# A change to a kernel

A Trainium2 kernel in raw Bass. Each change is traced through the code before it is run; then its result is given, and at the end why.

## The inputs

From the reference program:

~~~python
D_MODEL = 1024
BATCH = 1
SEQ = 1024
DEPTH = 2
DEC_BATCH = 8
DEC_SEQ = 8
PAST_LEN = 256
PAGE_SIZE = 128
MI_HEADS = 4
MI_DQK = 64
MI_DV = 128
MI_CHUNK = 64
GD_HEADS = 4
GD_DK = 128
GD_DV = 128
GD_CONV = 4
GD_CHUNK = 64
NSA_HEADS = 8
NSA_KV_HEADS = 2
HEAD_DIM = 64
CMP_BLOCK = 32
CMP_STRIDE = CMP_BLOCK // 2
CMP_HIDDEN = 256
SEL_BLOCK = 64
SEL_TOPN = 16
WINDOW = 512
FORCE_SCORE = 1e4
FOX_HEADS = 8
Q_BLOCK = 128
N_BUCKETS = 32
MAX_DISTANCE = 128
D_FF = 4 * D_MODEL
EPS = 1e-6
NEG_BIG = -1e30
N_EVEN = (DEPTH + 1) // 2
N_ODD = DEPTH // 2
MI_QKW = MI_HEADS * MI_DQK
MI_VW = MI_HEADS * MI_DV
GD_KW = GD_HEADS * GD_DK
GD_VW = GD_HEADS * GD_DV
GD_CONV_CH = 2 * GD_KW + GD_VW
EVEN_SPLITS = (MI_QKW, MI_QKW, MI_VW, MI_VW, MI_HEADS, MI_HEADS,
               GD_KW, GD_KW, GD_VW, GD_VW, GD_HEADS, GD_HEADS)
EVEN_MIX = MI_VW + GD_VW
NSA_KVW = NSA_KV_HEADS * HEAD_DIM
ODD_MIX = (NSA_HEADS + FOX_HEADS) * HEAD_DIM
kernel_name = 'hybrid_mlstm_gdn_nsa_fox_step'
~~~

The reference program's inputs, by name, type and shape:

~~~text
x_prompt: float32 [1, 1024, 1024]
x_sample: float32 [8, 8, 1024]
state_mlstm_c: float32 [1, 8, 4, 64, 128]
state_mlstm_n: float32 [1, 8, 4, 64]
state_mlstm_m: float32 [1, 8, 4]
state_gdn_s: float32 [1, 8, 4, 128, 128]
state_gdn_conv: float32 [1, 8, 3, 1536]
cache_nsa_kv: float32 [1, 20, 128, 4, 2, 64]
state_nsa_win: float32 [1, 8, 256, 2, 2, 64]
cache_fox_kv: float32 [1, 20, 128, 2, 8, 64]
cache_fox_logf: float32 [1, 20, 128, 8]
page_table: int32 [8, 2]
norm_mix: float32 [2, 1024]
norm_mlp: float32 [2, 1024]
norm_final: float32 [1024]
w_up: float32 [2, 1024, 4096]
w_down: float32 [2, 4096, 1024]
w_in_even: float32 [1, 1024, 3600]
w_out_even: float32 [1, 1024, 1024]
mi_b_i: float32 [1, 4]
mi_b_f: float32 [1, 4]
mi_norm: float32 [1, 512]
gd_conv_w: float32 [1, 4, 1536]
gd_a_log: float32 [1, 4]
gd_dt_bias: float32 [1, 4]
gd_norm: float32 [1, 128]
w_in_odd: float32 [1, 1024, 2848]
w_out_odd: float32 [1, 1024, 1024]
nsa_cmp_pos: float32 [1, 2, 32, 64]
nsa_cmp_w1: float32 [1, 2, 2048, 256]
nsa_cmp_w2: float32 [1, 2, 256, 64]
fox_b_f: float32 [1, 8]
rel_bias: float32 [32, 8]
~~~

## The kernel

This version passes the check below. Parts that the changes do not touch are left out, as marked.

~~~python
from contextlib import ExitStack, contextmanager
import numpy as np
import concourse.bass as bass
from concourse import mybir
F32 = mybir.dt.float32
F32R = mybir.dt.float32r
I32 = mybir.dt.int32
ALU = mybir.AluOpType
ACT = mybir.ActivationFunctionType
AX = mybir.AxisListType.X
P = 128
DM = 1024
KT = DM // P
# ... lines 14 to 18 left out
TP = 3 * CH
# ... lines 20 to 31 left out
        self.sem, self.values, self.count, self.first = handle, values, 0, not values
        self.seen = {}
    def mark(self, name, by=1):
        assert name not in self.seen, name
        self.count += by
        self.seen[name] = self.count
        return by
    def at(self, name):
        return 1 if self.first else self.values[name]
class Program:
# ... lines 42 to 44 left out
    def stage(self, name, steps=(), sems=()):
        nc = self.nc
        all_ = {}
        for s in steps:
            all_[s] = Steps(nc.alloc_semaphore(name=f"{name}_{s}"), self.values.get((name, s), {}))
        for s in sems:
            all_[s] = nc.alloc_semaphore(name=f"{name}_{s}")
        with nc.Block(no_gpsimd_drain=False) as block:
            yield block, all_
        for s in steps:
            self.found[(name, s)] = all_[s].seen
        nc.clear_and_free_semaphores([v.sem if isinstance(v, Steps) else v for v in all_.values()])
        nc.all_engine_barrier()
# ... lines 58 to 72 left out
def bank(ps, n):
    return ps[:, 512 * n:512 * (n + 1)]
ROUNDED = {}
def two_ways(nc, c, name, shape):
    with nc.sbuf_tensor(name + "_r32", shape, F32R) as rounded:
        ROUNDED[name] = rounded
    return c.enter_context(nc.sbuf_tensor(name, shape, F32))
# ... lines 80 to 112 stand in the diff
def first_load(sp, s, W, tiles):
    sp.dma_start(W["raw"][:, 0], weight_rows(tiles[0])).then_inc(s["first_raw"], 16)
def first_split(nc, pool, s, W):
    raw, half, one = W["raw"], W["half"], W["ones"][:].unsqueeze(1).to_broadcast([P, KT, P])
    pool.wait_ge(s["first_raw"], 16)
    nc.gpsimd.tensor_tensor(r32(half[0][:, 0]), raw[:, 0], one, ALU.mult).then_inc(s["first_high"], 1)
# ... lines 119 to 129 stand in the diff
        sums, row8, row_end = bank(ps, 7)[:, 0:NC + 1], ps[:, 3072:4096], bank(ps, 2)[:, CH:CH + TP - NPROMPT]
        width = [min(P, TP - P * i) for i in range(NC + 1)]
        def need(e, who, name):
            e.wait_ge(on[who].sem, on[who].at(name))
        @block.sync
        def _(sp):
            def put(n):
# ... lines 137 to 142 stand in the diff
                sp.dma_start(raw[:, g % 2], weight_rows(tiles[g])).then_inc(s[f"w{g % 2}"], 16)
                if g == 1:
                    for copy in arrive:
                        sp.dma_start(*copy).then_inc(s["arrive"], 16)
                if g == 3:
                    for copy in leave:
                        sp.dma_start(*copy).then_inc(s["leave"], 16)
                put(g - 4)
            if following:
                sp.wait_ge(s["split"], total)
                first_load(sp, s, W, following)
            for n in range(max(0, total - 4), total):
                put(n)
            if leave:
                sp.wait_ge(s["leave"], 16 * len(leave))
            if store:
# ... lines 159 to 164 stand in the diff
                if g >= 2:
                    pool.wait_ge(pe_.sem, pe_.at(("product", g - 2)))
                nc.gpsimd.tensor_tensor(r32(half[0][:, g % 2]), raw[:, g % 2], one, ALU.mult).then_inc(s["high"], 1)
                pool.wait_ge(s["high"], g)
                nc.gpsimd.tensor_tensor(r32(half[1][:, g % 2]), raw[:, g % 2], r32(half[0][:, g % 2]), ALU.subtract) \
                    .then_inc(s["split"], 1)
            if following:
                pool.wait_ge(pe_.sem, pe_.at(("product", total - 2)))
                first_split(nc, pool, s, W)
        @block.tensor
        def _(pe):
            def token_sums(squares):
                for i in range(NC + 1):
                    mm = pe.matmul(sums[0:width[i], i:i + 1], squares[:, P * i:P * i + width[i]], W["ones"][:, 0:1], start=True, stop=True)
                mm.then_inc(pe_.sem, pe_.mark("sums"))
            if norm and norm["total"] is not None:
                token_sums(norm["total"])
            for n, t in enumerate(tiles):
                pe.wait_ge(s["split"], n + 1)
                if n >= 2:
                    j = tiles[n - 2].get("release", len(tiles[n - 2]["steps"]) - 1)
                    need(pe, tiles[n - 2]["steps"][j][0], (n - 2, j))
                for k in range(KT):
                    if k in t.get("need", {}):
# ... lines 189 to 194 stand in the diff
                            mm = pe.matmul(view[n % 2][:, c, :], r32(half[a][:, n % 2, k, :]),
                                           r32(t["x"][b][:, k, CH * c:CH * (c + 1)]),
                                           start=(k == 0 and (a, b) == HALVES[0]), stop=(k == KT - 1 and (a, b) == HALVES[-1]))
                mm.then_inc(pe_.sem, pe_.mark(("product", n)))
                if norm and n == 0:
                    need(pe, "dve", "diag")
                    for i in range(NC + 1):
                        dst = row8[:, P * i:P * i + P] if i < NC else row_end
                        mm = pe.matmul(dst, W["ones"][0:width[i]], norm["diag"][0:width[i], i, 0:width[i]], start=True, stop=True)
                    mm.then_inc(pe_.sem, pe_.mark("spread"))
        def steps_of(who, e, E):
            for n, t in enumerate(tiles):
                for j, (eng, f, *after) in enumerate(t["steps"]):
                    if eng != who:
                        continue
                    if j == 0:
                        e.wait_ge(pe_.sem, pe_.at(("product", n)))
                        if norm and n == 0:
                            need(e, "act", "row")
                    for m, i in (after[0] if after else [(n, j - 1)]) if j else []:
                        need(e, tiles[m]["steps"][i][0], (m, i))
                    if store and n in store and j == len(t["steps"]) - 1:
                        e.wait_ge(s["stored"], 16 * (n + 1 - min(store)))
                    f(E, view[n % 2]).then_inc(on[who].sem, on[who].mark((n, j)))
        @block.scalar
        def _(act):
            if norm:
                if norm["total"] is not None:
                    need(act, "dve", "mean")
                    nc.scalar.activation(norm["r"], norm["r"], ACT.Sqrt).then_inc(act_.sem, act_.mark("root"))
# ... lines 225 to 230 stand in the diff
            V = nc.vector
            if norm:
                r = norm["r"]
                def low(k):
                    out, x, g, hi = norm["lows"][k]
                    V.scalar_tensor_tensor(out=r32(out), in0=x, scalar=g, in1=r32(hi), op0=ALU.mult, op1=ALU.subtract) \
                        .then_inc(dve_.sem, dve_.mark(("norm_low", k)))
                lows = list(range(len(norm["lows"])))
                if norm["total"] is not None:
                    V.memset(r, 1.0).then_inc(dve_.sem, dve_.mark("r"))
                    for k in lows[0:2]:
                        low(k)
# ... lines 243 to 245 left out
                    for k in lows[2:4]:
                        low(k)
                    need(dve, "act", "root")
                    V.reciprocal(r, r).then_inc(dve_.sem, dve_.mark("rstd"))
                    need(dve, "dve", "rstd")
                    lows = lows[4:]
                V.tensor_tensor(norm["diag"], norm["ident"][:].unsqueeze(1).to_broadcast([P, NC + 1, P]),
# ... lines 253 to 258 stand in the diff
def token_means(V, dve_, r, sums):
    V.tensor_scalar(r[:, 0:NC], sums[:, 0:NC], 1.0 / DM, EPS, ALU.mult, ALU.add).then_inc(dve_.sem, dve_.mark("mean0"))
    w = TP - NPROMPT
    V.tensor_scalar(r[0:w, NC:NC + 1], sums[0:w, NC:NC + 1], 1.0 / DM, EPS, ALU.mult, ALU.add).then_inc(dve_.sem, dve_.mark("mean"))
def v3(ap):
    return ap.rearrange("p (c n) -> p c n", n=CH)
def token_rows(i):
    return P if i < NC else NS
def load_x(pr, I, xT, hn, plain, xin, junk, state, hist, wcol, identr, gcol, rstd, ident, ps, following):
    nc = pr.nc
    hist_in, wrow = state[0:24, 0:1536], state[0:4, 1536:3072]
    with ExitStack() as c:
        with pr.stage("loadx", steps=["pe", "act", "dve", "pool"], sems=["x0", "x1", "pad", "state"] + FIRST) as (block, s):
# ... lines 272 to 277 left out
            def _(sp):
                for i in range(NC + 1):
                    if i >= 2:
                        sp.wait_ge(pe_.sem, pe_.at(("turned", i - 2)))
                        sp.wait_ge(act_.sem, act_.at(("square", i - 2)))
                    src = I["x_prompt"][0, P * i:P * (i + 1), :] if i < NC else \
                        I["x_sample"].rearrange("b t d -> (b t) d")
                    sp.dma_start(xin[0:token_rows(i), i % 2, :], src).then_inc(s[f"x{i % 2}"], 16)
                    if i == 4:
                        sp.dma_start(hist_in, I["state_gdn_conv"][0].rearrange("b j c -> (b j) c")).then_inc(s["state"], 16)
                        sp.dma_start(wrow, I["gd_conv_w"][0]).then_inc(s["state"], 16)
                first_load(sp, s, *following)
            @block.tensor
            def _(pe):
                for i in range(NC + 1):
# ... lines 293 to 297 left out
                    for k in range(KT):
# ... lines 299 to 309 left out
            def _(pool):
                nc.gpsimd.memset(plain[:, :, TOK:TP], 0.0).then_inc(s["pad"], 1)
                pool.wait_ge(s["pad"], 1)
                for i in range(NC + 1):
                    pool.wait_ge(act_.sem, act_.at(("high", i, 0)))
                    nc.gpsimd.tensor_tensor(r32(xT[:, 0:4, wide(i)]), xT[:, 0:4, wide(i)], r32(hn[:, 0:4, wide(i)]), ALU.subtract) \
                        .then_inc(pool_.sem, pool_.mark(("low", i)))
                    pool.wait_ge(pool_.sem, pool_.at(("low", i)))
                first_split(nc, pool, s, following[0])
            @block.scalar
            def _(act):
                def step(name, ins):
                    ins.then_inc(act_.sem, act_.mark(name))
                for i in range(NC + 1):
# ... lines 324 to 331 left out
                    step(("plain", i), nc.scalar.activation(plain[:, 0:4, P * i:P * i + r], turned(i, 0), ACT.Copy))
                    for j in (0, 1):
                        act.wait_ge(dve_.sem, dve_.at(("scaled", i, j)))
                        w = slice(4 * j, 4 * j + 4)
                        step(("high", i, j), nc.scalar.activation(r32(hn[:, w, wide(i)]), xT[:, w, wide(i)], ACT.Copy))
# ... lines 337 to 339 left out
            def _(dve):
# ... lines 341 to 346 left out
                def lower(i):
                    dve.wait_ge(act_.sem, act_.at(("high", i, 1)))
                    step(("low", i), V.tensor_tensor(r32(xT[:, 4:8, wide(i)]), xT[:, 4:8, wide(i)], r32(hn[:, 4:8, wide(i)]), ALU.subtract))
# ... lines 350 to 366 left out
def mlstm(pr, I, O, C, Z, GC, RT, arena, ps):
    nc = pr.nc
    with ExitStack() as c:
# ... lines 370 to 383 left out
        with pr.stage("mlstm", steps=["pe", "act", "dve"], sems=["ld", "st"]) as (block, s):
# ... lines 385 to 417 left out
                def need(st, name):
                    pe.wait_ge(st.sem, st.at(name))
# ... lines 420 to 482 left out
            def _(act):
                def need(st, name):
                    act.wait_ge(st.sem, st.at(name))
                for i in range(NC + 1):
# ... lines 487 to 499 left out
                    nc.scalar.activation(vt[0:r, :, 0:P], CU[0:r], ACT.Copy).then_inc(act_.sem, act_.mark(("vt", i)))
                    need(pe_, ("EB", i))
                    nc.scalar.activation(eb[:, :, 0:r], EB[:, :, 0:r], ACT.Copy).then_inc(act_.sem, act_.mark(("eb", i)))
# ... lines 503 to 509 left out
                def need(st, name):
                    dve.wait_ge(st.sem, st.at(name))
# ... lines 512 to 591 left out
def deltanet(pr, I, O, C, Z, GC, RT, beta_rows, bufs, ps):
# ... lines 593 to 598 left out
    S = long([P, 2, 4, P])
# ... lines 600 to 609 left out
    U, V, VT = (early([P, 32, 32]) for n in range(3))
# ... lines 611 to 642 left out
    with pr.stage("delta", steps=["pe", "act", "dve", "pool"], sems=["state", "beta", "low", "lower", "inverse"] + [f"x{i}" for i in range(NC)] + ["out"]) as (block, s):
        pe_, act_, dve_, pool_ = s["pe"], s["act"], s["dve"], s["pool"]
        @block.sync
        def _(sp):
            sp.dma_start(beta, beta_rows[:, 0:NPROMPT].rearrange("h (c t) -> h c t", t=32)).then_inc(s["beta"], 16)
            sp.dma_start(Sb, I["state_gdn_s"][0].rearrange("b h k v -> k (b h) v")).then_inc(s["state"], 16)
            for i in range(NC):
                sp.wait_ge(dve_.sem, dve_.at(("mt", i)))
                for b in range(4):
                    w = slice(32 * b, 32 * b + 32)
                    sp.dma_start(LOW[:, i, w, :].rearrange("h p t -> p h t"), mt[w, i, :, w]).then_inc(s["low"], 16)
            sp.wait_ge(s["low"], 16 * 4 * NC)
# ... lines 655 to 665 left out
            sp.wait_ge(dve_.sem, dve_.at(("S", NC - 1)))
# ... lines 667 to 669 left out
        def _(pe):
            def need(st, name):
                pe.wait_ge(st.sem, st.at(name))
            def done(mm_, name):
# ... lines 674 to 825 left out
        def _(act):
            A = nc.scalar
            def need(st, name):
                act.wait_ge(st.sem, st.at(name))
            def step(name, ins):
                ins.then_inc(act_.sem, act_.mark(name))
            def prepare(i):
                r, k = token_rows(i), order.index(i)
                D, E = dtile(i), etile(i)
# ... lines 835 to 887 left out
            def need(st, name):
                pool.wait_ge(st.sem, st.at(name))
# ... lines 890 to 940 left out
            def need(st, name):
                dve.wait_ge(st.sem, st.at(name))
# ... lines 943 to 960 left out
                    step(("last", i), V_.tensor_copy(elast[:, i].rearrange("p (h o) -> p h o", o=1), etile(i)[:, :, P - 1:P]))
# ... lines 962 to 1018 left out
                    step(("S", i), V_.tensor_copy(S[:, 1], SU))
# ... lines 1020 to 1031 left out
def layer0_products(pr, I, O, C, hn, low, Z, zg, GC, RT, row, rstd, W, conv_state, gate_tile, G, beta_rows, saved, room, ps):
# ... lines 1033 to 1035 left out
    xs, last, lastT = room([P, 2, NB, 11]), room([P, 12, 27]), room([27, 512])
# ... lines 1037 to 1066 left out
    with pr.stage("products", steps=["pe", "act", "dve", "pool"],
                  sems=["w0", "w1", "high", "split", "small", "keep", "saved", "beta", "st", "G0", "G1"]) as (block, s):
        pe_, act_, dve_, pool_ = s["pe"], s["act"], s["dve"], s["pool"]
# ... lines 1070 to 1075 left out
        def _(sp):
            sp.wait_ge(pool_.sem, pool_.at("gate_zero"))
            for q, c0 in enumerate([1536, 1540, 3592, 3596]):
                sp.dma_start(raw[:, 1, :, 32 * q:32 * q + 4], w[:, c0:c0 + 4].rearrange("(k p) m -> p k m", p=P),
                             allow_slow_non_contiguous=True).then_inc(s["w1"], 16)
            def weights(g):
                sp.wait_ge(s["split"], g - 1)
                sp.dma_start(raw[:, g % 2], w[:, column(g):column(g) + P].rearrange("(k p) m -> p k m", p=P)).then_inc(s[f"w{g % 2}"], 16)
            weights(2)
            sp.dma_start(saved, Z[:, 12:20, :].rearrange("p k t -> p (k t)")).then_inc(s["saved"], 16)
# ... lines 1086 to 1119 left out
        def _(pool):
# ... lines 1121 to 1127 left out
            pool.sem_inc(s["split"], 1)
            for g in range(1, total):
# ... lines 1130 to 1132 left out
                G_.tensor_tensor(r32(half[0][:, g % 2]), raw[:, g % 2], one, ALU.mult).then_inc(s["high"], 1)
                pool.wait_ge(s["high"], g)
                G_.tensor_tensor(r32(half[1][:, g % 2]), raw[:, g % 2], r32(half[0][:, g % 2]), ALU.subtract).then_inc(s["split"], 1)
        @block.tensor
        def _(pe):
            claimed = []
            def need(st, name):
                pe.wait_ge(st.sem, st.at(name))
# ... lines 1141 to 1147 left out
            def product(g):
                acc = claim(("product", g))
                pe.wait_ge(s["split"], g + 1)
# ... lines 1151 to 1173 left out
                mm.then_inc(pe_.sem, pe_.mark(("last", q)))
# ... lines 1175 to 1208 left out
        def _(act):
# ... lines 1210 to 1212 left out
            def need(st, name):
                act.wait_ge(st.sem, st.at(name))
# ... lines 1215 to 1217 left out
            def log_terms():
# ... lines 1219 to 1226 left out
                act.wait_ge(s["saved"], 16)
# ... lines 1228 to 1263 left out
        def _(dve):
# ... lines 1265 to 1267 left out
            def need(st, name):
                dve.wait_ge(st.sem, st.at(name))
# ... lines 1270 to 1287 left out
            def gates_2():
                dve.wait_ge(s["saved"], 16)
# ... lines 1290 to 1298 left out
                step("sp", V.scalar_tensor_tensor(out=R["g"], in0=R["g"], scalar=0.0, in1=R["t2"], op0=ALU.max, op1=ALU.add))
# ... lines 1300 to 1401 left out
def head_norms(pr, I, Z, which, G, gates, arena, W, following, ps):
# ... lines 1403 to 1405 left out
    with pr.stage("headnorm", steps=["pe", "act", "dve", "pool"], sems=["ld", "gates"] + FIRST) as (block, s):
        pe_, act_, dve_, pool_ = s["pe"], s["act"], s["dve"], s["pool"]
        sets = [ps[:, 1536 * k:1536 * (k + 1)].rearrange("p (c n) -> p c n", n=512)[:, :, 0:CH] for k in (0, 1)]
        @block.sync
        def _(sp):
            sp.dma_start(sumsel, I["c_sumsel"][:, 1]).then_inc(s["ld"], 16)
            sp.dma_start(rowsel, I["c_rowsel"]).then_inc(s["ld"], 16)
            sp.dma_start(eps, I["c_epsrow"][1]).then_inc(s["ld"], 16)
            sp.dma_start(gam[:, 0:4], I["mi_norm"][0].rearrange("(h v) -> v h", v=P), allow_slow_non_contiguous=True).then_inc(s["ld"], 16)
            sp.dma_start(gam[:, 4:5], I["gd_norm"].rearrange("a v -> v a")).then_inc(s["ld"], 16)
            first_load(sp, s, W, following)
            sp.dma_start(gates, G.rearrange("j p t -> p j t")).then_inc(s["gates"], 16)
        @block.gpsimd
        def _(pool):
            first_split(nc, pool, s, W)
            for j in range(8):
                pool.wait_ge(act_.sem, act_.at(("high", j)))
                z = Z[:, which[j], :]
                nc.gpsimd.tensor_tensor(r32(z), z, r32(Z[:, 8 + j, :]), ALU.subtract).then_inc(pool_.sem, pool_.mark(("low", j)))
                pool.wait_ge(pool_.sem, pool_.at(("low", j)))
        @block.scalar
        def _(act):
            for j in range(8):
                if j >= 2:
                    act.wait_ge(pe_.sem, pe_.at(("sum", j - 2)))
                nc.scalar.activation(sq[:, j % 2, :], Z[:, which[j], :], ACT.Square).then_inc(act_.sem, act_.mark(("sq", j)))
            act.wait_ge(dve_.sem, dve_.at("mean"))
            nc.scalar.activation(rows, rows, ACT.Sqrt).then_inc(act_.sem, act_.mark("root"))
            for j in range(8):
                act.wait_ge(dve_.sem, dve_.at(("gated", j)))
                nc.scalar.activation(r32(Z[:, 8 + j, :]), Z[:, which[j], :], ACT.Copy).then_inc(act_.sem, act_.mark(("high", j)))
# ... lines 1437 to 1466 left out
def residual_tiles(ws, x, xT, first, total=None, squares=None, high=None, low=None, gcols=None, rounded=True, need={}):
    tiles = []
# ... lines 1469 to 1482 left out
        steps = [("dve", add)]
# ... lines 1484 to 1490 left out
        tiles.append(dict(w=ws(n), x=x, steps=steps, release=0, need=need if n == 0 else {}))
    return tiles
def mlp(I, layer, xT, x, u, row, **ending):
    wu, wd = I["w_up"][layer], I["w_down"][layer]
    tiles = []
    for i in range(DFF // DM):
        for n in range(8):
# ... lines 1498 to 1501 left out
            def high(e, acc, n=n):
                return e.activation(r32(u[0][:, n, :]), u[1][:, n, :], ACT.Copy)
            def low(e, acc, n=n):
# ... lines 1505 to 1507 left out
        last = i == DFF // DM - 1
# ... lines 1509 to 1513 left out
        self.z, self.which = z, which
# ... lines 1515 to 1517 left out
def layer0(pr, I, O, Cc, xT, hn, wslots, row, rstd, gcols, ps):
    nc = pr.nc
    flat = xT[:].rearrange("p k t -> p (k t)")
    which = [4, 5, 6, 7, 16, 17, 18, 19]
    half = [wslots[:, 0:2], wslots[:, 2:4]]
    w = I["w_in_even"][0]
    saved = nc.dram_tensor("x_saved", [P, KT * TP], F32).ap()
    G = nc.dram_tensor("gate_tiles", [8, P, TP], F32).ap()
    beta_rows = nc.dram_tensor("beta_rows", [4, TP], F32).ap()
    with ExitStack() as c:
# ... lines 1528 to 1533 left out
        with ExitStack() as c2:
            W = {"raw": c2.enter_context(nc.sbuf_tensor("raw0", [P, 2, KT, P], F32)), "half": half, "ones": Cc["ones"]}
            small, gate_tile, identr = (c2.enter_context(nc.sbuf_tensor("small0", [P, 1500], F32)), two_ways(nc, c2, "gate_tile", [P, TP]),
# ... lines 1537 to 1573 left out
def panel_split(nc, pool, sem, done, panel, n, x):
# ... lines 1575 to 1577 left out
    src, one = panel["raw"][:, x], panel["ones"][:].unsqueeze(1).unsqueeze(1).to_broadcast([P, 4, blocks, P])
    hi, lo = (h[:, 4 * x:4 * x + 4] for h in panel["half"][n % 2])
# ... lines 1580 to 1584 left out
def token_major(pr, I, O, W, xs, panel, total, rstd, stage_buf, gates, ones, ps):
    nc = pr.nc
    units = [(n, i) for n in range(4) for i in range(NC + 1)]
    NSL = 4
    with pr.stage("tokmajor", steps=["pe", "act", "dve"],
                  sems=["w0", "w1", "first0", "first1", "halves", "gs", "hist"] + [f"out{k}" for k in range(NSL)]) as (block, s):
        pe_, act_, dve_ = s["pe"], s["act"], s["dve"]
# ... lines 1592 to 1603 left out
        def _(pool):
            for n in (1, 2, 3):
                for x in (0, 1):
                    pool.wait_ge(s[f"w{x}"], landed[n])
                    if n >= 2:
                        pool.wait_ge(pe_.sem, pe_.at((n - 2, NC)))
                    panel_split(nc, pool, s["halves"], 4 * (n - 1) + 2 * x, panel, n, x)
# ... lines 1611 to 1617 left out
                sp.wait_ge(dve_.sem, dve_.at(("first_low", x)))
# ... lines 1619 to 1663 left out
                        pe.wait_ge(dve_.sem, dve_.at(("first_low", k // 4)))
# ... lines 1665 to 1690 left out
        def _(act):
            for x in (0, 1):
                act.wait_ge(s[f"first{x}"], 16)
                src, hl = firsts(x)
                nc.scalar.activation(hl[0], src, ACT.Copy).then_inc(act_.sem, act_.mark(("first_high", x)))
            act.wait_ge(dve_.sem, dve_.at("mean"))
            nc.scalar.activation(rstd, rstd, ACT.Sqrt).then_inc(act_.sem, act_.mark("root"))
            act.wait_ge(dve_.sem, dve_.at("rstd"))
            half(act, act_, 0)
            act.wait_ge(dve_.sem, dve_.at(("read", 2 * NC + 1)))
            act.wait_ge(act_.sem, act_.at(("read", 2 * NC)))
            nc.scalar.activation(gates[:, :, 0:24], gates[:, :, 0:24], ACT.Sigmoid).then_inc(act_.sem, act_.mark("gates"))
# ... lines 1703 to 1711 left out
                dve.wait_ge(act_.sem, act_.at(("first_high", x)))
                src, hl = firsts(x)
                nc.vector.tensor_tensor(hl[1], src, hl[0], ALU.subtract).then_inc(dve_.sem, dve_.mark(("first_low", x)))
# ... lines 1715 to 1728 left out
        pe_, act_, dve_ = s["pe"], s["act"], s["dve"]
# ... lines 1730 to 1751 left out
        def _(pool):
            first_split(nc, pool, s, following[0])
        @block.tensor
        def _(pe):
            pe.wait_ge(dve_.sem, dve_.at("LT"))
            for i in range(NC):
                t = pe.transpose(ps[0:8, P * i:P * (i + 1)], LT[:, i, :], C["ident"][:])
            t.then_inc(pe_.sem, pe_.mark("lf"))
            pe.wait_ge(s["pages"], 16 * 2 * NB)
            for g in range(2):
                t = pe.transpose(bank(ps, 4)[0:NS, P * g:P * (g + 1)], L[:, g].rearrange("p b h -> p (b h)"), C["ident"][:])
            t.then_inc(pe_.sem, pe_.mark("past"))
        @block.scalar
        def _(act):
            act.wait_ge(dve_.sem, dve_.at("z"))
            nc.scalar.activation(e, z, ACT.Abs).then_inc(act_.sem, act_.mark("abs"))
            act.wait_ge(act_.sem, act_.at("abs"))
            nc.scalar.activation(e, e, ACT.Exp, scale=-1.0).then_inc(act_.sem, act_.mark("exp"))
            act.wait_ge(act_.sem, act_.at("exp"))
            nc.scalar.activation(e, e, ACT.Ln, bias=1.0).then_inc(act_.sem, act_.mark("l1"))
# ... lines 1772 to 1776 left out
            def need(name):
                dve.wait_ge(dve_.sem, dve_.at(name))
# ... lines 1779 to 1792 left out
def bias_tables(pr, I, C, foxsel, B, Bc, Bs, Bcs, BT, BcT, relx, oh, rev, arena, ps):
# ... lines 1794 to 1798 left out
    with pr.stage("bias", steps=["pe", "act", "dve"], sems=["ld", "rows", "byd", "windows", "bydT", "windowsT", "foxsel"]) as (block, s):
        pe_, act_, dve_ = s["pe"], s["act"], s["dve"]
# ... lines 1801 to 1846 left out
        def _(dve):
# ... lines 1848 to 1864 left out
            nc.vector.tensor_tensor(r32(BcT[32:48, :]), turned, r32(BcT[0:16, :]), ALU.subtract).then_inc(dve_.sem, dve_.mark("BcT_low"))
# ... lines 1866 to 1871 left out
def compress(pr, I, O, C, W, kcD, kcS, vcP, vcS, arena, ps):
    nc = pr.nc
    X = [arena([P, 3072]) for _ in range(2)]
    w1 = [arena([P, 16, 256]) for _ in range(2)]
    w2 = [arena([P, 2, P]) for _ in range(2)]
    pos = [arena([P, 16]) for _ in range(2)]
    NSL = 4
# ... lines 1879 to 1883 left out
    with pr.stage("compress", steps=["pe", "act", "dve"], sems=["w"] + [f"t{k}" for k in range(NSL)]) as (block, s):
        pe_, act_, dve_ = s["pe"], s["act"], s["dve"]
# ... lines 1886 to 1903 left out
            def need(st, name):
                pe.wait_ge(st.sem, st.at(name))
# ... lines 1906 to 1950 left out
        def _(act):
            for kv in range(2):
                act.dma_start(w1[kv], I["nsa_cmp_w1"][0, kv].rearrange("(a q) m -> q a m", q=P)).then_inc(s["w"], 16)
# ... lines 1954 to 1989 left out
def fox_attention(pr, I, O, C, T, mix, two, rest, ps):
# ... lines 1991 to 1995 left out
    V, prob, mixq = rest([P, NC, 4, 3 * HD]), rest([P, 3, 512]), rest([P, NC, 2, HD])
# ... lines 1997 to 1999 left out
    flat = mix[:].rearrange("p k t -> p (k t)")
# ... lines 2001 to 2007 left out
    KA, KB, QA, QB, QM = range(5)
# ... lines 2009 to 2012 left out
    steps = [(u, kt) for u, (h, s) in enumerate(units) for kt in range(4 * s + 4)]
    N = len(steps)
    first = {u: min(n for n in range(N) if steps[n][0] == u) for u in range(len(units))}
    last = {u: max(n for n in range(N) if steps[n][0] == u) for u in range(len(units))}
# ... lines 2017 to 2039 left out
    with pr.stage("fox", steps=["pe", "act", "dve", "pool"], sems=["k0", "k1", "v", "cst", "copy0", "copy1", "row0", "row1"]) as (block, s):
        pe_, act_, dve_, pool_ = s["pe"], s["act"], s["dve"], s["pool"]
# ... lines 2042 to 2048 left out
        def halves(e, h):
            x = h % 2
            e.wait_ge(pool_.sem, pool_.at(("k_high", h)))
            e.dma_start(plain(piece(x, KB)[own[x]]), plain(piece(x, KA)[own[x]])).then_inc(s[f"copy{x}"], 16)
            e.dma_start(plain(piece(x, KB)[aug[x] + 1:aug[x] + 3, :]), plain(nF[h:h + 1])).then_inc(s[f"copy{x}"], 16)
            e.wait_ge(act_.sem, act_.at(("q_high", h)))
            e.dma_start(plain(piece(x, QA)[own[1 - x]]), plain(piece(x, QA)[own[x]])).then_inc(s[f"copy{x}"], 16)
            e.dma_start(plain(piece(x, QM)[own[x]]), plain(piece(x, QA)[own[x]])).then_inc(s[f"copy{x}"], 16)
# ... lines 2057 to 2084 left out
        def _(pe):
            def need(st, name):
                pe.wait_ge(st.sem, st.at(name))
# ... lines 2088 to 2105 left out
            def maxima(m):
# ... lines 2107 to 2110 left out
                if m == 12 * h:
                    pe.wait_ge(s[f"copy{x}"], 64 * (h // 2 + 1))
# ... lines 2113 to 2181 left out
        def _(act):
            def need(st, name):
                act.wait_ge(st.sem, st.at(name))
# ... lines 2185 to 2189 left out
            for j in range(4):
                need(pe_, ("kf", j, 0))
                nc.scalar.activation(kf[:, j, 0:512], bank(ps, 2 * j), ACT.Copy).then_inc(act_.sem, act_.mark(("kf", j)))
            q_high(1)
            for n in range(N + 1):
# ... lines 2195 to 2205 left out
                if n in mix_step:
                    j, q = mix_step[n]
                    need(pe_, ("mix", j, q))
                    nc.scalar.activation(mix[:, 4 + j, 512 * q:512 * (q + 1)], MISC, ACT.Copy).then_inc(act_.sem, act_.mark(("mix", j, q)))
# ... lines 2210 to 2242 left out
            def need(st, name):
                dve.wait_ge(st.sem, st.at(name))
# ... lines 2245 to 2313 left out
def nsa_attention(pr, I, O, C, W, T, mix, two, rest, ps):
    nc = pr.nc
    Q, gates = T["Q"], T["gates"]
    KA = {"sel": two([P, 2, NPROMPT]), "win": two([P, 2, NPROMPT]), "cmp": two([P, 2, 64])}
# ... lines 2318 to 2320 left out
    E, BcT = two([48, 64]), T["BcT"]
    V = {"sel": rest([P, NC, 3 * HD]), "win": rest([P, NC, 3 * HD]), "cmp": rest([64, 3 * HD])}
# ... lines 2323 to 2326 left out
    flat = mix[:].rearrange("p k t -> p (k t)")
# ... lines 2328 to 2342 left out
    steps = [(u, kind, kt) for u, (g, i) in enumerate(units) for kind in kinds for kt in span(kind, i)]
    N = len(steps)
    first = {u: min(n for n in range(N) if steps[n][0] == u) for u in range(U)}
    last = {u: max(n for n in range(N) if steps[n][0] == u) for u in range(U)}
# ... lines 2347 to 2375 left out
    with pr.stage("nsa", steps=["pe", "act", "dve", "pool"],
                  sems=["k", "v", "cst", "qs", "vc", "copy_k", "copy0", "copy1", "copy2", "row0", "row1", "row2"]) as (block, s):
        pe_, act_, dve_, pool_ = s["pe"], s["act"], s["dve"], s["pool"]
# ... lines 2379 to 2391 left out
        def _(sp):
# ... lines 2393 to 2413 left out
            def double(u):
                g, i = units[u]
                sp.wait_ge(act_.sem, act_.at(("q_high", u)))
                sp.dma_start(plain(QA[own[1 - g], u % 3, :]), plain(QA[own[g], u % 3, :])).then_inc(s[f"copy{u % 3}"], 16)
# ... lines 2418 to 2430 left out
        def _(pe):
            def need(st, name):
                pe.wait_ge(st.sem, st.at(name))
# ... lines 2434 to 2447 left out
            def maxima(m):
# ... lines 2449 to 2452 left out
                if m == mine[u][0]:
                    pe.wait_ge(s[f"copy{u % 3}"], 16 * (u // 3 + 1))
# ... lines 2455 to 2536 left out
        def _(act):
            def need(st, name):
                act.wait_ge(st.sem, st.at(name))
# ... lines 2540 to 2549 left out
            for kind in kinds:
                if kind != "cmp":
                    need(pe_, ("turned", kind))
                for g in (0, 1):
# ... lines 2554 to 2559 left out
                    nc.scalar.activation(to, src, ACT.Copy).then_inc(act_.sem, act_.mark(("k_high", kind, g)))
# ... lines 2561 to 2582 left out
        def _(pool):
# ... lines 2584 to 2605 left out
            done = 0
# ... lines 2607 to 2612 left out
        def _(dve):
# ... lines 2614 to 2616 left out
            def need(st, name):
                dve.wait_ge(st.sem, st.at(name))
# ... lines 2619 to 2689 left out
            step("E", V_.tensor_copy(r32(E), Eraw))
# ... lines 2691 to 2694 left out
            for kind in kinds:
                for g in (0, 1):
                    need(act_, ("k_high", kind, g))
                    if kind == "cmp":
                        to, src, hi = KA["cmp"][own[1 - g], g, 1:64], T["kcD"][own[g], g, :], KA["cmp"][own[g], g, 1:64]
                    else:
                        to, hi = KA[kind][own[1 - g], g, :], KA[kind][own[g], g, :]
# ... lines 2702 to 2725 left out
def sample_attention(pr, I, O, C, W, T, mix, arena, ps):
# ... lines 2727 to 2739 left out
    with pr.stage("sample", steps=["pe", "act", "dve"], sems=["in0", "in1"]) as (block, s):
        pe_, act_, dve_ = s["pe"], s["act"], s["dve"]
# ... lines 2742 to 2744 left out
        def _(sp):
            for b in range(NB):
                x, st = b % 2, s[f"in{b % 2}"]
                if b >= 2:
                    sp.wait_ge(pe_.sem, pe_.at(("pv", b - 2)))
                for g in range(2):
                    page = sp.value_load(W["pages"][0:1, 2 * b + g:2 * b + g + 1], min_val=0, max_val=NPOOL - 1)
                    sp.dma_start(pages[x][:, g], I["cache_nsa_kv"][0, bass.ds(page, 1), :, 2:4].rearrange("o t a g d -> t (o a g d)")).then_inc(st, 16)
                    sp.dma_start(foxs[x][:, g], I["cache_fox_kv"][0, bass.ds(page, 1)].rearrange("o t a h d -> t (o a h d)")).then_inc(st, 16)
                sp.dma_start(wins[x], I["state_nsa_win"][0, b].rearrange("(g t) a k d -> t g (a k d)", t=P)).then_inc(st, 16)
                sp.dma_start(new[x][:, 0:256], O["s_nsa_kv"][0, b, :, 2:4].rearrange("t a g d -> t (a g d)")).then_inc(st, 16)
                sp.dma_start(new[x][:, 256:512], W["win"][NPROMPT + NT * b:NPROMPT + NT * (b + 1)]).then_inc(st, 16)
                sp.dma_start(new[x][:, 512:1536], O["s_fox_kv"][0, b].rearrange("t a h d -> t (a h d)")).then_inc(st, 16)
        @block.tensor
        def _(pe):
            def need(st, name):
                pe.wait_ge(st.sem, st.at(name))
# ... lines 2762 to 2809 left out
        def _(act):
            def need(st, name):
                act.wait_ge(st.sem, st.at(name))
            for b in range(NB):
                for n in (1, 3, 5):
                    need(pe_, ("kT", b, n))
                    nc.scalar.activation(kT[:, n, :], bank(ps, n)[:, 0:TK], ACT.Copy).then_inc(act_.sem, act_.mark(("kT", b, n)))
# ... lines 2817 to 2828 left out
            def need(st, name):
                dve.wait_ge(st.sem, st.at(name))
# ... lines 2831 to 2873 left out
                step(("on", h), V.tensor_copy(dst, OUTN[64 * g:64 * g + 64, :, NT * h:NT * (h + 1)]))
                dst = mix[64 * x:64 * x + 64, 4 + h // 2, NPROMPT:TOK].rearrange("p (b t) -> p b t", t=NT)
                step(("of", h), V.tensor_copy(dst, OUTF[64 * x:64 * x + 64, h // 2, :, NT * x:NT * (x + 1)]))
            step("pad", V.memset(mix[:, :, TOK:TP], 0.0))
def layer1(pr, I, O, C, xT, hn, wslots, row, rstd, ps):
    nc = pr.nc
    W = {"win": nc.dram_tensor("win_rows", [TOK, 256], F32).ap(), "gates": nc.dram_tensor("gate_rows", [NS, 24], F32).ap()}
    xflat, wflat = xT[:].rearrange("p k t -> p (k t)"), wslots[:].rearrange("p a k m -> p (a k m)")
    with ExitStack() as c:
        def sb(n, shape, dt=F32):
            return c.enter_context(nc.sbuf_tensor(n, shape, dt))
        T = {"Q": two_ways(nc, c, "Q", [P, 8, TP]), "gates": sb("gates", [P, NC + 1, 32]), "F": sb("F", [P, NPROMPT]), "FS": sb("FS", [NS, TK]),
# ... lines 2886 to 2891 left out
        with pr.stage("const1", sems=["ld"]) as (block, s):
            @block.sync
            def _(sp):
                sp.dma_start(W["pages"][:], I["page_table"].rearrange("b (g o) -> o (b g)", o=1)).then_inc(s["ld"], 16)
                sp.dma_start(W["rowvalid"][:], I["c_rowvalid"]).then_inc(s["ld"], 16)
                sp.wait_ge(s["ld"], 32)
# ... lines 2898 to 2908 left out
        tiles = []
# ... lines 2910 to 2914 left out
        with ExitStack() as c2:
# ... lines 2916 to 2919 left out
            stream(pr, "queries", ps, Wq, tiles,
                   norm=dict(total=None, r=rstd, diag=qflat[:, 6 * TP:6 * TP + (NC + 1) * P].rearrange("p (i n) -> p i n", n=P), row=row[:], lows=[], ident=C["ident"]))
# ... lines 2922 to 2936 left out
def write_y(pr, O, C, scaled, total, rstd, rows, ps):
    nc = pr.nc
    with pr.stage("writey", steps=["pe", "act", "dve"], sems=["y0", "y1"]) as (block, s):
        pe_, act_, dve_ = s["pe"], s["act"], s["dve"]
        sums = bank(ps, 7)[:, 0:NC + 1]
        @block.tensor
        def _(pe):
            for i in range(NC + 1):
                w = min(P, TP - P * i)
                mm = pe.matmul(sums[0:w, i:i + 1], total[:, P * i:P * i + w], C["ones"][:, 0:1], start=True, stop=True)
            mm.then_inc(pe_.sem, pe_.mark("sums"))
            for i in range(NC + 1):
                r = token_rows(i)
                if i >= 3:
                    pe.wait_ge(act_.sem, act_.at(i - 3))
                    pe.wait_ge(dve_.sem, dve_.at(i - 3))
                for k in range(KT):
                    t = pe.transpose(bank(ps, 2 * (i % 3) + k // 4)[0:r, P * (k % 4):P * (k % 4 + 1)], scaled[:, k, P * i:P * i + r], C["ident"][:])
                t.then_inc(pe_.sem, pe_.mark(i))
        def half(e, st, b):
            for i in range(NC + 1):
# ... lines 2958 to 2962 left out
                op = nc.vector.tensor_scalar(dst, src, scale, None, ALU.mult) if b else nc.scalar.activation(dst, src, ACT.Copy, scale=scale)
                op.then_inc(st.sem, st.mark(i))
        @block.scalar
        def _(act):
            act.wait_ge(dve_.sem, dve_.at("mean"))
            nc.scalar.activation(rstd, rstd, ACT.Sqrt).then_inc(act_.sem, act_.mark("root"))
            act.wait_ge(dve_.sem, dve_.at("rstd"))
            half(act, act_, 0)
        @block.vector
        def _(dve):
            nc.vector.memset(rstd, 1.0).then_inc(dve_.sem, dve_.mark("r"))
            dve.wait_ge(pe_.sem, pe_.at("sums"))
            dve.wait_ge(dve_.sem, dve_.at("r"))
            token_means(nc.vector, dve_, rstd, sums)
            dve.wait_ge(act_.sem, act_.at("root"))
            nc.vector.reciprocal(rstd, rstd).then_inc(dve_.sem, dve_.mark("rstd"))
            dve.wait_ge(dve_.sem, dve_.at("rstd"))
            half(dve, dve_, 1)
        @block.sync
        def _(sp):
            for i in range(NC + 1):
                sp.wait_ge(act_.sem, act_.at(i))
                sp.wait_ge(dve_.sem, dve_.at(i))
                dst = O["y_prompt"][0, P * i:P * (i + 1), :] if i < NC else O["y_sample"].rearrange("b t d -> (b t) d")
                sp.dma_start(dst, rows[0:token_rows(i), i % 2, :]).then_inc(s[f"y{i % 2}"], 16)
            sp.wait_ge(s["y0"], 16 * 5)
            sp.wait_ge(s["y1"], 16 * 4)
# ... lines 2990 to 2994 left out
def constants():
# ... lines 2996 to 3023 left out
    k["onehot_rev"] = oh[:, ::-1].copy()
    k["turnover"] = np.eye(P, dtype=f)[::-1].copy()
# ... lines 3026 to 3043 left out
    k["causalT"], k["farT"] = k["causal"].T.copy(), k["farmask"].T.copy()
# ... lines 3045 to 3056 left out
def load_constants(pr, I, names, tiles, stage="const"):
    with pr.stage(stage, sems=["ld"]) as (block, s):
        @block.sync
        def _(sp):
            for n in names:
                sp.dma_start(tiles[n][:], I["c_" + n]).then_inc(s["ld"], 16)
            sp.wait_ge(s["ld"], 16 * len(names))
def program(nc, I, O, values):
    pr = Program(nc, values)
    with ExitStack() as c:
        xT = two_ways(nc, c, "xT", [P, KT, TP])
# ... lines 3068 to 3070 left out
        ps = c.enter_context(nc.psum_tensor("ps", [P, 8 * 512], F32))
        row = two_ways(nc, c, "row", [P, TP])
        rstd = c.enter_context(nc.sbuf_tensor("rstd", [P, NC + 1], F32))[:]
        gcols = c.enter_context(nc.sbuf_tensor("gcols", [P, 5, KT], F32))
        with pr.stage("const", sems=["ld"]) as (block, s):
            @block.sync
            def _(sp):
                for n in C:
                    sp.dma_start(C[n][:], I["c_" + n]).then_inc(s["ld"], 16)
                gains = [I["norm_mix"][0], I["norm_mlp"][0], I["norm_mix"][1], I["norm_mlp"][1], I["norm_final"]]
                for n, g in enumerate(gains):
                    sp.dma_start(gcols[:, n], g.rearrange("(k p) -> p k", p=P), allow_slow_non_contiguous=True).then_inc(s["ld"], 16)
                sp.wait_ge(s["ld"], 16 * (len(C) + len(gains)))
        with ExitStack() as c2:
            hn = two_ways(nc, c2, "hn", [P, KT, TP])
            wslots = two_ways(nc, c2, "wslots", [P, 4, KT, P])
            layer0(pr, I, O, C, xT, hn, wslots, row, rstd, gcols, ps)
            half = [wslots[:, 0:2], wslots[:, 2:4]]
            flat = xT[:].rearrange("p k t -> p (k t)")
            saved = nc.dram_tensor("x_saved1", [P, KT * TP], F32).ap()
            for layer in (0, 1):
                with ExitStack() as c3:
                    low = two_ways(nc, c3, f"low{layer}", [P, KT, TP])
                    raw = c3.enter_context(nc.sbuf_tensor(f"rawm{layer}", [P, 2, KT, P], F32))
                    W = {"raw": raw, "half": half, "ones": C["ones"]}
                    u = [two_ways(nc, c3, f"u{layer}{n}", [P, KT, TP]) for n in (0, 1)]
                    x, hidden, lows = (hn, low), u, [(low[:, k, :], xT[:, k, :], gcols[:, 1, k:k + 1], hn[:, k, :]) for k in range(KT)]
# ... lines 3098 to 3105 stand in the diff
                    else:
                        ending = dict(total=row[:], squares=lambda n: low[:, n, :], high=hn, low=xT, gcols=gcols[:, 2])
# ... lines 3108 to 3114 stand in the diff
                    if layer:
                        write_y(pr, O, C, u[0], row[:], rstd, low[:].rearrange("p k t -> p (k t)")[:, 0:2 * DM].rearrange("p (a n) -> p a n", a=2), ps)
                        continue
                with ExitStack() as c3:
                    names1 = ["samplemask"]
                    C1 = dict(C)
                    for n in names1:
                        C1[n] = c3.enter_context(nc.sbuf_tensor("sb_" + n, list(I["c_" + n].shape), F32))
                    C1["foxsel"] = row[0:NS, 0:NB * NS].rearrange("p (b r) -> p b r", b=NB)
                    load_constants(pr, I, names1, C1, "const2")
                    layer1(pr, I, O, C1, xT, hn, wslots, row, rstd, ps)
# ... lines 3126 to 3145 left out
    _, values = build({})
    nc, _ = build(values)
    r = _run(nc, [arrays], core_ids=[0])
    return tuple(r.results[0][f"out_{k}"] for k, _ in _OUTS)
~~~

## The check

Each version is built for the chip and then run in the instruction-level simulator with its race detector on. The run must end, and the outputs must be finite and agree with the reference within bounds. A version can fail by a data race, a semaphore race, a deadlock, NaN or inf, wrong values, a read of memory that it has not written, or a refusal by the build. The simulator fills memory that was never written with NaN and refuses most reads of bytes that still belong to an earlier tile. The race detector takes semaphore waits and drains, with what follows from them, as order. Queue order serves between TensorE's matmuls and transposes, except in the row-tile case below; on another engine it does not order a compute instruction's write after an earlier compute instruction's read, whatever the distance. It also counts as data races, when nothing orders them, two engines on one PSUM bank and 32-partition quadrant, reads included; two matmuls from different row tiles of one tiling mode into one bank and quadrant; and two Pool instructions in which different Q7 cores both read or both write the same 16 partitions, the cores being counted from each operand's start partition. A wait on an engine's compute instruction covers its earlier compute instructions. Most reads of SBUF or PSUM bytes last written under another tensor's name are refused, padding included.

## Change 1, to the kernel above

~~~diff
--- before.py
+++ after.py
@@ -80,33 +80,6 @@
 def r32(ap):
     return bass.AP(tensor=ROUNDED[ap.tensor.name], offset=ap.offset, ap=ap.ap)
 HALVES = ((1, 0), (0, 1), (0, 0))
-def split(pr, name, tiles, copy=None, following=None):
-    nc = pr.nc
-    with pr.stage(name, sems=["high", "low_dve", "low_pool", "moved"] + (FIRST if following else [])) as (block, s):
-        def lows(e, E, which, done):
-            for k in which:
-                src, hi, lo = tiles[k]
-                e.wait_ge(s["high"], k + 1)
-                E.tensor_tensor(r32(lo), src, r32(hi), ALU.subtract).then_inc(s[done], 1)
-        @block.sync
-        def _(sp):
-            if following:
-                first_load(sp, s, *following)
-            if copy:
-                sp.dma_start(*copy).then_inc(s["moved"], 16)
-                sp.wait_ge(s["moved"], 16)
-        @block.scalar
-        def _(act):
-            for src, hi, lo in tiles:
-                nc.scalar.activation(r32(hi), src, ACT.Copy).then_inc(s["high"], 1)
-        @block.vector
-        def _(dve):
-            lows(dve, nc.vector, [k for k in range(len(tiles)) if k % 3 != 1], "low_dve")
-        @block.gpsimd
-        def _(pool):
-            if following:
-                first_split(nc, pool, s, following[0])
-            lows(pool, nc.gpsimd, [k for k in range(len(tiles)) if k % 3 == 1], "low_pool")
 def weight_rows(t):
     return t["w"].rearrange("(k p) m -> p k m", p=P)
 FIRST = ["first_raw", "first_high", "first_low"]
@@ -119,11 +92,11 @@
     pool.wait_ge(s["first_high"], 1)
     nc.gpsimd.tensor_tensor(r32(half[1][:, 0]), raw[:, 0], r32(half[0][:, 0]), ALU.subtract).then_inc(s["first_low"], 1)
     pool.wait_ge(s["first_low"], 1)
-def stream(pr, name, ps, W, tiles, following=None, arrive=(), leave=(), norm=None, store=None):
+def stream(pr, name, ps, W, tiles, following=None, arrive=(), leave=(), norm=None, store=None, halves=()):
     nc = pr.nc
     total = len(tiles)
     raw, half, one = W["raw"], W["half"], W["ones"][:].unsqueeze(1).to_broadcast([P, KT, P])
-    with pr.stage(name, steps=["pe", "act", "dve"], sems=["w0", "w1", "high", "split", "arrive", "leave", "stored"] + (FIRST if following else [])) as (block, s):
+    with pr.stage(name, steps=["pe", "act", "dve"], sems=["w0", "w1", "high", "split", "arrive", "leave", "stored"] + (FIRST if following or halves else [])) as (block, s):
         pe_, act_, dve_ = s["pe"], s["act"], s["dve"]
         on = {"act": act_, "dve": dve_}
         view = [ps[:, 1536 * k:1536 * (k + 1)].rearrange("p (c n) -> p c n", n=512)[:, :, 0:CH] for k in (0, 1)]
@@ -137,6 +110,8 @@
                 if store and n in store:
                     need(sp, tiles[n]["steps"][0][0], (n, 0))
                     sp.dma_start(*store[n]).then_inc(s["stored"], 16)
+            if halves:
+                first_load(sp, s, W, tiles)
             for g in range(1, total):
                 if g >= 2:
                     sp.wait_ge(s["split"], g - 1)
@@ -159,6 +134,8 @@
                 sp.wait_ge(s["stored"], 16 * len(store))
         @block.gpsimd
         def _(pool):
+            if halves:
+                first_split(nc, pool, s, W)
             pool.sem_inc(s["split"], 1)
             for g in range(1, total):
                 pool.wait_ge(s[f"w{g % 2}"], 16 * ((g + 1) // 2))
@@ -189,6 +166,10 @@
                         m = t["need"][k]
                         need(pe, tiles[m]["steps"][-1][0], (m, len(tiles[m]["steps"]) - 1))
                     for a, b in HALVES:
+                        if halves and n == 0 and (a, b) == (1, 0):
+                            need(pe, "act", ("half_high", k))
+                        if halves and n == 0 and (a, b) == (0, 1):
+                            need(pe, "dve", ("half_low", k))
                         if norm and n == 0 and norm["lows"] and (a, b) == (0, 1):
                             need(pe, "dve", ("norm_low", k))
                         for c in range(3):
@@ -225,6 +206,8 @@
                 act.wait_ge(pe_.sem, pe_.at("spread"))
                 nc.scalar.activation(norm["row"][:, 0:NPROMPT], row8, ACT.Copy).then_inc(act_.sem, act_.mark("row8"))
                 nc.scalar.activation(norm["row"][:, NPROMPT:TP], row_end, ACT.Copy).then_inc(act_.sem, act_.mark("row"))
+            for k, (x, hi, lo) in enumerate(halves):
+                nc.scalar.activation(r32(hi), x, ACT.Copy).then_inc(act_.sem, act_.mark(("half_high", k)))
             steps_of("act", act, nc.scalar)
         @block.vector
         def _(dve):
@@ -253,6 +236,9 @@
                                 r.unsqueeze(2).to_broadcast([P, NC + 1, P]), ALU.mult).then_inc(dve_.sem, dve_.mark("diag"))
                 for k in lows:
                     low(k)
+            for k, (x, hi, lo) in enumerate(halves):
+                need(dve, "act", ("half_high", k))
+                V.tensor_tensor(r32(lo), x, r32(hi), ALU.subtract).then_inc(dve_.sem, dve_.mark(("half_low", k)))
             if arrive:
                 dve.wait_ge(s["arrive"], 16 * len(arrive))
             steps_of("dve", dve, V)
@@ -3098,8 +3084,6 @@
                     if layer:
                         last = residual_tiles(lambda n: I["w_out_odd"][0][:, P * n:P * (n + 1)], (low, hn), xT, 0,
                                               total=row[:], squares=lambda n: u[1][:, n, :], high=u[0], low=u[1], gcols=gcols[:, 3])
-                        split(pr, "mixed_halves", [(hn[:, k, :], low[:, k, :], hn[:, k, :]) for k in range(KT)], copy=(flat, saved),
-                              following=(W, last))
                         x, hidden, lows = u, (low, hn), []
                         ending = dict(total=row[:], squares=lambda n: u[1][:, n, :], high=u[0], gcols=gcols[:, 4], rounded=False)
                         store = None
@@ -3108,7 +3092,8 @@
                         store = {56 + n: (saved[:, TP * n:TP * (n + 1)], xT[:, n, :]) for n in range(KT)}
                     tiles = mlp(I, layer, xT, x, hidden, row[:], **ending)
                     if layer:
-                        stream(pr, "wout1", ps, W, last, following=tiles)
+                        stream(pr, "wout1", ps, W, last, following=tiles, arrive=[(flat, saved)],
+                               halves=[(hn[:, k, :], low[:, k, :], hn[:, k, :]) for k in range(KT)])
                     stream(pr, f"mlp{layer}", ps, W, tiles, store=store,
                            norm=dict(total=row[:], r=rstd, diag=hidden[1][:].rearrange("p k t -> p (k t)")[:, 6 * TP:6 * TP + (NC + 1) * P]
                                      .rearrange("p (i n) -> p i n", n=P), row=row[:], lows=lows, ident=C["ident"]))
~~~

### Trace

1. Hunks in the diff's order.
 - `split` is deleted. It held its own stage, an Activation copy for the high halves, DVE/Pool subtractions for the low halves, the `moved` copy and an optional first weight load and split.
 - `stream` gains `halves=()`, and FIRST (`first_raw`, `first_high`, `first_low`) is allocated if `following or halves`.
 - The SP block gains a `first_load(sp, s, W, tiles)` at its head, into `raw[:, 0]`.
 - The Pool block gains a `first_split(nc, pool, s, W)` at its head, into `half[0][:, 0]` and `half[1][:, 0]`.
 - PE gains waits on `("half_high", k)` and `("half_low", k)` at n == 0.
 - Activation gains eight copies hn to low. DVE gains eight subtractions into hn.
 - The layer-1 call of `split` goes. `wout1` gets `arrive=[(flat, saved)]` and `halves`, and keeps `following=tiles`.

2. Does any caller still need `split`? The only printed call is removed. Callers inside the omitted lines cannot be checked. What it supplied was the weights of tile 0, both activation halves, the xT restore, and a barrier at the end of its stage. Each needs a replacement inside `wout1`.

3. Activation halves. The tuples are (x=hn[k], hi=low[k], lo=hn[k]), and `last` has `x=(low, hn)`, so index 0 is the high half and index 1 the low half. With HALVES = (1,0), (0,1), (0,0), the b=0 operand is met first at (1,0), guarded by `need(pe, "act", ("half_high", k))`. The b=1 operand is met at (0,1), guarded by `need(pe, "dve", ("half_low", k))`. For k=0, 3 and 7 the guards name the same k as the matmul. Tiles n=1..7 come later on PE, which has already passed all sixteen waits. The operands are covered.

4. Is the in-place low half ordered? Activation reads hn[:, k] and writes low[:, k] through its r32 name. DVE then waits for `("half_high", k)`, reads hn[:, k] under its F32 name and low under r32, and writes hn under r32. That wait orders the write after Activation's read. No other k touches the same columns. Both engines work in SBUF only, with the operand forms the deleted block used. Each `mark` name occurs once per k, so its assert holds.

5. Could these waits close a cycle? The Activation copies wait for nothing when `norm` is None. DVE's subtractions wait only for Activation, and only afterwards for `arrive`. PE waits for both, and for split >= 1. SP's loads start with no wait. No engine waits for a later step of its own chain, so no deadlock appears here.

6. The restore of xT. SP issues it at `g == 1`, adding 16 to `arrive`. DVE waits for `16 * len(arrive)` = 16 before `steps_of`. The residual tile's step 0 is `("dve", add)`, so DVE's use follows. A later step with default dependencies needs step j-1, which follows that add. `saved` was written by an earlier stage, whose `stored` wait is printed. This move looks covered by `dve.wait_ge(s["arrive"], ...)`.

7. The first weight tile. `wout1` has total = 8 output tiles of 128 columns (DM = 1024). SP's first DMA fills `raw[:, 0]` and brings `first_raw` to 16. Pool waits for 16, writes `half[0][:, 0]` (`first_high` = 1), waits for 1, writes `half[1][:, 0]` (`first_low` = 1), and waits for 1. Only then does `pool.sem_inc(s["split"], 1)` run, so PE's split >= 1 covers tile 0. SP's g=1 load goes to slot 1; g=2 reloads slot 0 only after `s["split"] >= 1`. The `high` count is untouched: g=1 waits for high >= 1, g=7 for high >= 7. The head is sound.

8. The tail uses the same three semaphores, since `following` is also set. Is anything reset between? The stage clears semaphores only after the block. Values at the tail before the second load are first_raw=16, first_high=1, first_low=1. SP runs `sp.wait_ge(s["split"], total)`, meaning 8, then `first_load(sp, s, W, following)`, a DMA writing `raw[:, 0]` that takes first_raw from 16 toward 32.

9. Pool's side of the tail: after g=7 it waits for `("product", total - 2)`, product 6, then enters `first_split`. Its line is `pool.wait_ge(s["first_raw"], 16)`, a constant 16. The head load already supplied 16, so this wait asks nothing of the second DMA. The next instruction reads `raw[:, 0]` while that DMA writes the same bytes. Does product 6 imply the DMA landed? Product 6 depends on split >= 7 and earlier PSUM releases, none of which depends on the following load. Does any other semaphore cover it? `w0` belongs to the loop loads only. So the DMA write and the Pool read are unordered on every schedule. In wall time the load may well finish first, since product 6 is long, but that creates no order. The DMA page of the Trainium skill, in its rules on completion, gives the completion semaphore as the only ordering for landed data.

10. The same fault inside the Pool pair: `pool.wait_ge(s["first_high"], 1)` is already met by the head's increment, so the second subtraction reads `half[0][:, 0]` without waiting for the second multiply. The final `first_low` wait is stale likewise, though the head's writes are complete. The check accepts waits and drains as order on Pool, not queue position, so this is a second unordered pair.

11. Is it instead a semaphore race? The second DMA is issued after split = 8, which follows Pool's first `first_raw` wait, so that first wait can be met only by the first load. The second wait's threshold was already reached by the same increments. No waiter covers the second load's completion before the stage's clear, so an increment unordered with the clear is also possible, but it comes after the Pool read. In the old arrangement the split stage and wout1 had separate FIRST allocations and each constant was reached once per stage.

12. Weighing: the halves and restore moves close through their waits. Reusing FIRST twice in one block leaves the Pool read of `raw[:, 0]` unordered with the following tile's DMA write, certain on every schedule, and met before the clear of `first_raw`. Wrong values would need the DMA to be late, and would rank behind the detector. The forecast is a data race in `wout1`'s tail.

Verdict before the run: it fails with a data race (chance of passing: 3 in 100).

### Result

The version failed with a data race.

~~~text
RaceCondition: Single-core race (core 0)
READ(rawm1) without proper synchronization with prior op WRITE(rawm1) that updates wout1_first_raw to 32, but this READ only waited on wout1_first_raw >= 16 since its last clear or decrement (450 increments before that are not counted). The prior op is SDMA packets on HWDGE queue of SP (qSPDynamicHW) engines 0,1,2,3,4,5,6,7,8,9,10,11,12,13,14,15 (#627 on engine 0).
Prior Instruction I-23873 :  SP DMACopy wait:S[wout1_split]>=8 out=[dt.float32@rawm1_set:[[2048, 128], [128, 8], [1, 128]]] in=[dt.float32@in_w_up_set+4194304:[[4096, 128], [524288, 8], [1, 128]]] queue=qSPDynamicHW mode=Copy oob_is_err=True cce_op=AluOpType.bypass single_packet=False ant_dge_precooked=True  update:S[wout1_first_raw]+=16
Current Instruction I-23918 :  PL TensorTensor wait:S[wout1_first_raw]>=16 out=[dt.float32r@wslots_r32_set:[[4096, 128], [1, 1024]]] in=[dt.float32@rawm1_set:[[2048, 128], [1, 1024]], dt.float32@sb_ones_set:[[128, 128], [0, 8], [1, 128]]] op=AluOpType.mult  update:S[wout1_first_high]++1
~~~

## Trying a fix

Steps 9 and 10 found it: the tail load takes wout1_first_raw to 32, but I-23918 waits only for 16 before it reads rawm1. The tail's first_high and first_low constants are equally stale. Each needs the second round's count when halves is set.

~~~diff
--- before.py
+++ after.py
@@ -86,11 +86,11 @@
 def first_load(sp, s, W, tiles):
     sp.dma_start(W["raw"][:, 0], weight_rows(tiles[0])).then_inc(s["first_raw"], 16)
-def first_split(nc, pool, s, W):
+def first_split(nc, pool, s, W, turn=1):
     raw, half, one = W["raw"], W["half"], W["ones"][:].unsqueeze(1).to_broadcast([P, KT, P])
-    pool.wait_ge(s["first_raw"], 16)
+    pool.wait_ge(s["first_raw"], 16 * turn)
     nc.gpsimd.tensor_tensor(r32(half[0][:, 0]), raw[:, 0], one, ALU.mult).then_inc(s["first_high"], 1)
-    pool.wait_ge(s["first_high"], 1)
+    pool.wait_ge(s["first_high"], turn)
     nc.gpsimd.tensor_tensor(r32(half[1][:, 0]), raw[:, 0], r32(half[0][:, 0]), ALU.subtract).then_inc(s["first_low"], 1)
-    pool.wait_ge(s["first_low"], 1)
+    pool.wait_ge(s["first_low"], turn)
 def stream(pr, name, ps, W, tiles, following=None, arrive=(), leave=(), norm=None, store=None, halves=()):
     nc = pr.nc
@@ -148,5 +148,5 @@
             if following:
                 pool.wait_ge(pe_.sem, pe_.at(("product", total - 2)))
-                first_split(nc, pool, s, W)
+                first_split(nc, pool, s, W, 2 if halves else 1)
         @block.tensor
         def _(pe):
~~~

The tail in wout1 now waits for 32, 2 and 2; other calls keep 16, 1 and 1. The second load is issued after split reaches 8, hence after Pool's first first_raw wait, so sharing the semaphore is safe. Both increments exist, so no deadlock follows. The remaining risk is a hidden fault in the moved xT restore or the halves, whose left-out tile steps cannot be read; their printed waits look complete. Chance of passing: 90 in 100.

The patched version passed the check.

The pass confirms that the tail waits of 32, 2 and 2 are reached and that the moved halves and xT restore show no fault in the simulator; the patched version was not run on a chip. The patch cures the fault and gives up no part of the change. The `first_high` and `first_low` edits were not tested alone. No other printed stage calls `first_split` twice.

## Why change 1 failed

The deciding rule is that data has landed only once the full increment has arrived, so a second use of one semaphore, with no clear or decrement of it in between, needs the first use's count as well. It comes from the message and the Trainium skill's DMA page. Before the change the separate `mixed_halves` stage, its cleared semaphores and an all-engine barrier kept the counts apart. On a chip, Pool could split leftover weights of tile 6 as the first MLP tile.

The trace in hindsight. The forecast of a data race was right, and step 9 decided it. Its "since product 6 is long" is a guess that no printed timing supports; the verdict does not use it. Step 7's "total = 8 output tiles" leaned on left-out lines of `residual_tiles`; the message's `wout1_split>=8` confirms it.

The second pair of step 10, the stale `first_high` wait, is not named by the message and was not run alone; the patched version waits for 2 there. It also waits for `first_raw` 32 before the stage's clear, which removes the doubt in step 11. The patched version's pass supports steps 3 to 6 under the simulator.

To carry over. When a stage's work is merged into another that already calls the same helper, recount every semaphore the helper waits on by constant. Where the semaphore is neither cleared, decremented nor replaced by another between the uses, and the wait is to give the order, the second use's target must include the first use's increments, and the second use's increments should come after the first use's wait or after the increments that it counted.
